# A change to a kernel

A Trainium2 kernel in raw Bass. Each change is traced through the code before it is run; then its result is given, and at the end why.

## The inputs

From the reference program:

~~~python
D_MODEL = 1024
BATCH = 1
SEQ = 256
DEPTH = 1
HEAD_DIM = 64
Q_BLOCK = 128
RMS_EPS = 1e-6
NEG_INF = -1e30
FORCE_SCORE = 1e9
N_BUCKETS = 32
BUCKET_EXACT = 16
BUCKET_MAX_DIST = 2048
A_HEADS = 4
A_CMP_LEN = 32
A_CMP_STRIDE = 16
A_PHI_HIDDEN = 128
A_SEL_BLOCK = 64
A_SEL_TOPK = 16
A_WINDOW = 512
B_GROUPS = ((128, 1), (512, 4), (2048, 16))
B_HEADS_PER_GROUP = 2
B_HEADS = B_HEADS_PER_GROUP * len(B_GROUPS)
C_HEADS = 4
D_HEADS = 4
D_Q_LORA = 256
D_KV_LORA = 128
D_NOPE = 64
D_ROPE = 32
D_VDIM = 64
ROPE_THETA = 10000.0
D_FF = 2816
FFN_CONV_WIDTH = 3
N_BRANCHES = 4
IN_SPLITS = (
    A_HEADS * HEAD_DIM,
    6 * HEAD_DIM,
    3 * A_HEADS,
    3 * B_HEADS * HEAD_DIM,
    3 * C_HEADS * HEAD_DIM,
    C_HEADS,
    D_Q_LORA,
    D_KV_LORA,
    D_ROPE,
)
D_IN = sum(IN_SPLITS)
A_OUT = A_HEADS * HEAD_DIM
B_OUT = B_HEADS_PER_GROUP * HEAD_DIM
C_OUT = C_HEADS * HEAD_DIM
D_OUT = D_HEADS * D_VDIM
DEPTH_2 = 2
CHUNK = 64
N_MEM = 256
EPS = 1e-6
IDX_HEADS = 8
def setup_inputs(seed=0):
    out = dict(first_inputs(seed))
    for name, value in second_inputs(seed + 1).items():
        if name != "x":
            out[name + "_2"] = value
    return out
def setup_inputs(seed=0):
    import zlib
    import numpy as np
    out = dict(_drawn_inputs(seed))
    spreads = {}
    factors = {'mla_q_norm': 3.219,
     'l0_ffn1_norm_2': 7.658,
     'l0_mix_norm_2': 3.895,
     'l0_a_q_norm_2': 8.0,
     'l0_a_k_norm_2': 8.0,
     'l0_idx_k_norm_2': 6.261,
     'l0_b_q_norm_2': 8.0,
     'l0_b_k_norm_2': 8.0,
     'l0_b_lq1_2': 8.0,
     'l0_b_lk1_2': 8.0,
     'l0_b_lq2_2': 21.416,
     'l0_b_subln_2': 8.0,
     'l0_mem_norm_2': 8.0,
     'l0_mem_src_norm_2': 8.0,
     'l0_mem_q_norm_2': 8.0,
     'l0_mem_k_norm_2': 8.0,
     'l0_ffn2_norm_2': 8.0,
     'l1_ffn1_norm_2': 8.0,
     'l1_mix_norm_2': 8.0,
     'l1_c_q_norm_2': 8.0,
     'l1_c_k_norm_2': 8.0,
     'l1_c_rel_bias_2': 4.272,
     'l1_mem_norm_2': 8.0,
     'l1_mem_src_norm_2': 8.0,
     'l1_mem_q_norm_2': 8.0,
     'l1_mem_k_norm_2': 8.0,
     'l1_ffn2_norm_2': 32.293,
     'l0_b_lk2_2': 8.0}
    for name, (base, spread) in spreads.items():
        noise = np.random.default_rng([zlib.crc32(name.encode()), seed]).standard_normal(out[name].shape)
        drawn = base * np.exp(spread * noise) if base else spread * noise
        out[name] = jnp.asarray(drawn.astype(out[name].dtype))
    for name, factor in factors.items():
        out[name] = (out[name] * factor).astype(out[name].dtype)
    return out
~~~

## The kernel

This version passes the check below. Parts that the changes do not touch are left out, as marked.

~~~python
import math
import numpy as np
import concourse.bass as bass
from concourse import mybir
F32 = mybir.dt.float32
F32R = mybir.dt.float32r
ACT = mybir.ActivationFunctionType
ALU = mybir.AluOpType
AX = mybir.AxisListType
P = 128
S = 256
NB = S // P
D = 1024
KT = D // P
DH = 64
FF = 2816
FT = FF // P
EPS = 1e-6
NEG = -1e30
TAKEN = -3e38
HALF = 512
# ... lines 22 to 24 left out
TOE = 384
# ... lines 26 to 37 left out
class Columns:
    def __init__(self, **widths):
        self.at, self.n = {}, 0
        for name, w in widths.items():
            self.at[name] = (self.n, w)
            self.n += w
# ... lines 44 to 48 left out
PARAM = Columns(mla_q=2, mla_kv=1, a_q=1, a_k=1, idx_k=1, b_q=1, b_k=1, subln=1, c_q=1, c_k=1,
                mq0=1, mk0=1, mq1=1, mk1=1, conv_w=3 * 2 * FT, conv_b=2 * FT, cmp_pos=32,
                gains=14 * KT, w2k=P, w2v=DH, lam=4 * DH, f_bias=4, rel=10, t5=12)
ROWS = ["attn_pre", "ffn_pre", "attn_post", "ffn_post", "l0_ffn1", "l0_mix", "l0_src", "l0_mem", "l0_ffn2",
# ... lines 53 to 84 left out
class Matrix:
    def __init__(self, first, count, width):
        self.first, self.count, self.width = first, count, width
        self.per = SLOT // width
        self.slots = -(-count // self.per)
    def slot(self, i):
        return self.first + i // self.per
# ... lines 92 to 95 left out
def by_chunk(w, width, chunks=None):
# ... lines 97 to 102 left out
def first_in_columns():
    h64 = lambda base, i: list(range(base + 64 * i, base + 64 * i + 64))
    a_q, kv, b, c = 0, 256, 652, 1804
# ... lines 106 to 115 left out
    rows = (h64(kv, 3) + h64(kv, 5) + list(range(640, 652)) + list(range(b + 768, b + 1152))
            + list(range(c + 512, c + 768)) + list(range(2572, 2576)) + list(range(2576, 2992)))
# ... lines 118 to 122 left out
def stream_plan():
    plan = [("in_t", 15 * KT, P), ("in_n", 3 * KT, HALF), ("mla", 3, HALF), ("phi", 32, P)]
    for i in range(4):
        plan += [(f"gate{i}", 2 * KT, HALF), (f"branch{i}", 2 if i == 1 else 4, HALF)]
    plan += [("w_o", 2 * KT, HALF), ("up", FT * 2 * KT, P), ("down", 2 * FT, HALF)]
# ... lines 128 to 137 stand in the diff
        out[name] = Matrix(first, count, width)
        first += out[name].slots
    return out, first
def pack_stream(x):
    plan, slots = stream_plan()
# ... lines 143 to 147 left out
    tiles, rows = first_in_columns()
# ... lines 149 to 160 left out
    for layer in range(2):
# ... lines 162 to 172 left out
            pieces["even_out"] = by_tile(g("w_out"), HALF)
        else:
            pieces["odd"] = by_chunk(g("w_in"), HALF)
            pieces["odd_out"] = by_tile(g("w_out"), HALF)
    for name, m in plan.items():
        assert len(pieces[name]) == m.count, name
        for i, piece in enumerate(pieces[name]):
# ... lines 180 to 192 left out
    for layer in range(2):
# ... lines 194 to 212 left out
def pack_band_bias(x):
    table = x["l1_c_rel_bias_2"]
    return np.ascontiguousarray(table[511 - np.arange(TOE)].T)
NAMES = ["squares_ready", "sums_ready", "means_ready", "roots_ready", "rows_scaled", "tiles_turned",
         "turned_by_act", "turned_by_dve", "highs_ready", "banks_filled", "drained_by_act", "drained_by_dve",
# ... lines 218 to 224 stand in the diff
    def __call__(self, instruction):
        self.n += 1
        instruction.then_inc(self.sem, 1)
        self.engine.wait_ge(self.sem, self.n)
class Core:
    def __init__(self, nc, stream):
        self.nc = nc
        self.plan, self.slots = stream_plan()
# ... lines 233 to 243 left out
        self.xh = t("xh", [P, KT, S], F32R)
        self.xl = t("xl", [P, KT, S], F32R)
# ... lines 246 to 252 left out
        turned = self.top
# ... lines 254 to 267 left out
        self.gain = t("gain", [P, 2, D])
        self.inv = t("inv", [P, 8])
# ... lines 270 to 272 left out
        self.param = t("param", [P, PARAM.n])
# ... lines 274 to 278 left out
        self.ident = CONST(self.const, "ident")
        self.products = self.u[:, 1, 2600:3368].rearrange("p (b g h d) -> p b g h d", b=NB, g=3, h=2)
        self.bank = [nc.alloc_psum_tensor(f"bank{i}", [P, HALF], F32) for i in range(8)]
        sem = nc.alloc_semaphore
# ... lines 283 to 289 stand in the diff
    def tile(self, name, shape, dtype=F32):
        size = int(np.prod(shape[1:])) * 4
        out = self.nc.alloc_sbuf_tensor_at(name, shape, dtype, offset=self.top)
# ... lines 293 to 297 left out
    def split_high(self, act, last):
        for n in range(self.act_next, min(last + LEAD, self.slots - 1) + 1):
            act.wait_ge(self.slot_loaded[n % RING], 16 * (n // RING + 1))
            act.activation(self.high[:, n % RING, :], self.raw[:, n % RING, :], ACT.Copy).then_inc(self.high_split, 1)
            self.act_next = n + 1
    def split_low(self, dve, last):
        for n in range(self.dve_next, min(last + LEAD, self.slots - 1) + 1):
            dve.wait_ge(self.high_split, n + 1)
            if n in self.unsplit:
                dve.drain().then_inc(self.low_split, 1)
                self.dve_next = n + 1
                continue
            dve.tensor_tensor(self.low[:, n % RING, :], self.raw[:, n % RING, :],
                              self.high[:, n % RING, :].bitcast(F32), ALU.subtract).then_inc(self.low_split, 1)
            self.dve_next = n + 1
    def piece(self, pe, m, i, width=None):
        if i % m.per == 0:
            pe.wait_ge(self.low_split, m.slot(i) + 1)
        at, r = m.offset(i), m.slot(i) % RING
        cut = slice(at, at + (width or m.width))
        return self.high[:, r, cut], self.low[:, r, cut]
    def release(self, instruction, m, i):
        if m.ends_slot(i):
            instruction.then_inc(self.slot_used, 1)
    def finish_output(self, instruction, m, i, s):
        instruction.then_inc(self.slot_used if m.ends_slot(i) else s["banks_filled"], 1)
    def wait_output(self, engine, m, i, s, others):
        if m.ends_slot(i):
            engine.wait_ge(self.slot_used, m.slot(i) + 1)
        else:
            engine.wait_ge(s["banks_filled"], others)
def mm3(pe, out, left, right, start, stop):
    (lh, ll), (rh, rl) = left, right
    pe.matmul(out, lh, rh, start=start, stop=False)
    pe.matmul(out, lh, rl, start=False, stop=False)
    return pe.matmul(out, ll, rh, start=False, stop=stop)
def mm(pe, out, left, right, start, stop):
    return pe.matmul(out, left, right, start=start, stop=stop)
# ... lines 336 to 338 left out
class Stage:
    def __init__(self, core):
        self.core = core
    def tensor(self, pe, s):
        pass
    def scalar(self, act, s):
        pass
    def vector(self, dve, s):
        pass
    def gpsimd(self, pool, s):
        pass
class Setup(Stage):
    def __init__(self, core, dram):
        super().__init__(core)
        self.dram = dram
        self.table = core.u[:, 0, 0:TABLE.n]
    def loads(self):
        c, dram = self.core, self.dram
        return [(c.const[:, :], dram["const"]), (c.param[:, :], dram["param"]), (self.table, dram["table"]),
                (c.h[:, :, :], dram["x"].rearrange("(b p) d -> p b d", p=P))]
    def tensor(self, pe, s):
        c = self.core
        pe.wait_ge(c.first_loaded, 16 * len(self.loads()))
        mm(pe, c.bank[0][0:10, 0:TOE], PARAM(c.param, "rel")[0:32], TABLE(self.table, "hot_rel")[0:32],
           True, True).then_inc(s["out_ready"], 1)
        mm(pe, c.bank[1][0:12, 0:TOE], PARAM(c.param, "t5")[0:32], TABLE(self.table, "hot_t5")[0:32],
           True, True).then_inc(s["out_ready"], 1)
    def scalar(self, act, s):
        self.core.split_high(act, 0)
    def vector(self, dve, s):
        c = self.core
        c.split_low(dve, 0)
        dve.wait_ge(s["out_ready"], 2)
        dve.tensor_tensor(c.small_rows[0:10, 0, :], c.bank[0][0:10, 0:TOE], TABLE(self.table, "rel_mask")[0:10],
                          ALU.add).then_inc(s["out_taken"], 1)
        dve.tensor_copy(c.small_rows[0:12, 1, :], c.bank[1][0:12, 0:TOE]).then_inc(s["out_taken"], 1)
class Loads:
    def __init__(self, *pairs):
        self.pairs = pairs
    def start(self, core, pool):
        for dst, src in self.pairs:
            pool.dma_start(dst, src).then_inc(core.loaded, 16)
            core.loads += 1
    def finish(self, core, pool):
        pool.wait_ge(core.loaded, 16 * core.loads)
# ... lines 384 to 388 left out
class Turn(Stage):
    def __init__(self, core, batches, base=0):
        super().__init__(core)
        self.base, self.batches = base, []
# ... lines 393 to 410 left out
        return sum(engine in b for b in self.by[:g + 1])
# ... lines 412 to 414 left out
        for g, need, sources, width, kind, dst, gain in self.batches[n][1]:
# ... lines 416 to 425 left out
    def square_rows(self, act, s, n):
        c = self.core
        segments, _, cols = self.batches[n]
        for i, src, factor, at in segments:
# ... lines 430 to 433 left out
            act.activation(sq, src, ACT.Square).then_inc(s["squares_ready"], 1)
# ... lines 435 to 438 left out
        for g, need, sources, width, kind, dst, gain in self.batches[n][1]:
# ... lines 440 to 452 left out
        for i, src, factor, at in segments:
# ... lines 454 to 459 left out
        for i, src, factor, at in segments:
# ... lines 461 to 467 left out
        for i, src, factor, at in segments:
# ... lines 469 to 475 left out
        for g, need, sources, width, kind, dst, gain in self.batches[n][1]:
# ... lines 477 to 492 left out
    def tensor(self, pe, s):
        for n in range(len(self.batches)):
            self.turn_rows(pe, s, n)
    def scalar(self, act, s):
        for n in range(len(self.batches)):
            self.square_rows(act, s, n)
            self.copy_high(act, s, n)
    def vector(self, dve, s):
        step = Steps(dve, s["dve_step"])
        for n in range(len(self.batches)):
            self.scale_rows(dve, s, n, step)
            self.copy_low(dve, s, n)
class Source:
    def __init__(self, core, rows, dst, tiles=KT, gain=None, norm=False, base=2):
        self.core, self.rows, self.dst, self.tiles, self.norm = core, rows, dst, tiles, norm
        self.banks = {0: (0, 1, 2, 3), 4: (4, 5, 6, 7), 2: (4, 5, 6, 7, 2, 3)}[base]
        n = ROWS.index(gain) * KT if gain else None
        self.gain = PARAM(core.param, "gains")[:, n:n + KT] if gain else None
    def bank(self, k):
        return self.core.bank[self.banks[k % len(self.banks)]][:, 0:S]
    def tensor(self, pe, s, first=0, end=KT):
        for k in range(first, min(end, self.tiles)):
            if k >= len(self.banks):
                pe.wait_ge(s["low_turned"], k - len(self.banks) + 1)
            for b in range(NB):
                last = pe.transpose(self.bank(k)[:, b * P:(b + 1) * P], self.rows[:, b, k * P:(k + 1) * P],
                                    self.core.ident)
            last.then_inc(s["rows_turned"], 1)
# ... lines 521 to 557 left out
        dve.tensor_scalar(c.inv[:, 0:2], c.inv[:, 0:2], 1.0 / D, EPS, ALU.mult, ALU.add).then_inc(s["norm_means"], 1)
# ... lines 559 to 561 left out
        dve.tensor_scalar(c.inv[:, 4:6], c.inv[:, 2:4], factor, None, ALU.mult).then_inc(s["scaled_ready"], 1)
# ... lines 563 to 568 left out
        dve.tensor_copy(c.inv_row[:, :], c.bank[7][:, 0:S]).then_inc(s["row_ready"], 1)
        dve.wait_ge(s["row_ready"], 1)
class ProjectTurned(Stage):
    def __init__(self, core, name, tiles, source, dram, loads):
        super().__init__(core)
        self.dram = dram
        self.m, self.tiles, self.source, self.loads = core.plan[name], tiles, source, loads
        self.last = [(t + 1) * KT - 1 for t in range(tiles)]
        self.others = [sum(not self.m.ends_slot(i) for i in self.last[:t + 1]) for t in range(tiles)]
    def gpsimd(self, pool, s):
        c = self.core
        for rows, n, heads in (("rel_rows", 0, 10), ("t5_rows", 1, 12)):
            pool.dma_start(self.dram[rows], c.small_rows[0:heads, n, :]).then_inc(c.bounced, 16)
        pool.wait_ge(c.bounced, 32)
        self.loads.start(c, pool)
        self.loads.finish(c, pool)
# ... lines 585 to 599 left out
    def scalar(self, act, s):
        self.source.scalar(act, s)
        self.core.split_high(act, self.m.slot(self.last[-1]))
    def vector(self, dve, s):
        c = self.core
        self.source.vector(dve, s, row=True)
        for t in range(self.tiles):
            c.split_low(dve, self.m.slot(self.last[t]))
            if t == 0:
                self.source.take_row(dve, s)
            c.wait_output(dve, self.m, self.last[t], s, self.others[t])
            dve.tensor_tensor(c.t[:, t, :], c.bank[t % 4][:, 0:S], c.inv_row[:, :], ALU.mult)\
               .then_inc(s["drained_by_dve"], 1)
class Project(Stage):
    def __init__(self, core, x, jobs, loads=None, source=None, scale=False, batches=None,
                 masked=0):
        super().__init__(core)
        self.masked = masked
        self.source, self.scale = source, scale
        self.x, self.jobs, self.loads = x, jobs, loads
        self.turn = Turn(core, batches or [None] * len(jobs), base=4)
        ends = [j[0].ends_slot(j[1] + len(j[2]) - 1) for j in jobs]
        self.others = [sum(not e for e in ends[:n + 1]) for n in range(len(jobs))]
    def gpsimd(self, pool, s):
        if self.masked:
            pool.memset(self.core.bias[0:DH, 0:self.masked, S - DH:S], NEG)
        if self.loads:
            self.loads.start(self.core, pool)
            self.loads.finish(self.core, pool)
# ... lines 629 to 633 left out
        xh, xl = self.x
        if self.source:
            self.source.tensor(pe, s)
        for n, (m, i0, kts, width, dst) in enumerate(self.jobs):
# ... lines 638 to 662 left out
        for n, (m, i0, kts, width, dst) in enumerate(self.jobs):
# ... lines 664 to 675 left out
        step = Steps(dve, s["dve_step"])
        if self.source:
            self.source.vector(dve, s)
        for n, (m, i0, kts, width, dst) in enumerate(self.jobs):
# ... lines 680 to 694 left out
    def __init__(self, core, name, x, kts, factor=1.0, gain=None, loads=None, source=None):
        super().__init__(core)
        self.source = source
        self.m, self.x, self.kts, self.factor, self.gain, self.loads = core.plan[name], x, kts, factor, gain, loads
    def gpsimd(self, pool, s):
        if self.loads:
            self.loads.start(self.core, pool)
            self.loads.finish(self.core, pool)
    def tensor(self, pe, s):
        c, m = self.core, self.m
        xh, xl = self.x
# ... lines 706 to 742 left out
        step = Steps(dve, s["sum_step"])
# ... lines 744 to 762 left out
class Ffn(Residual):
    def __init__(self, core, up, down, source, factor=1.0, gain=None, conv=False, loads=None):
        super().__init__(core, down, (core.hh, core.hl), FT, factor, gain, loads)
        self.up, self.conv, self.rows = core.plan[up], conv, source
        work = core.square[:, :, :].rearrange("p a b -> p (a b)")
        part = lambda at, n, w: work[:, at:at + n * w].rearrange("p (n w) -> p n w", n=n)
        self.product = part(0, 2, S)
        self.silu = part(2 * S, 3, S)
        self.mixed = part(2 * S, 3, HALF)
        self.scaled_in = part(2 * S + 3 * HALF, 2, HALF)
# ... lines 773 to 793 left out
    def scalar(self, act, s):
# ... lines 795 to 800 left out
        for step in range(FT + 1 + late):
# ... lines 802 to 818 left out
            if 0 <= step - late - 1 < FT:
                f = step - late - 1
                act.wait_ge(s["gates_ready"], f + 1)
                act.activation(c.hh[:, f, :], self.product[:, f % 2, :], ACT.Copy).then_inc(s["highs_ready"], 1)
        Residual.scalar(self, act, s)
    def vector(self, dve, s):
        c = self.core
        self.rows.vector(dve, s, self.factor, row=True)
# ... lines 827 to 830 left out
        for step in range(FT + 2 + late):
            if step < FT:
                f = step
                dve.wait_ge(c.slot_used, self.up.first + f + 1)
# ... lines 835 to 845 left out
                else:
                    if f >= 3:
                        dve.wait_ge(s["gates_ready"], f - 2)
                    dve.tensor_tensor(self.silu[:, f % 3, :], ps[:, 0:S], row, ALU.mult).then_inc(s["convolved"], 1)
            if self.conv and 0 <= step - 1 < FT:
                f = step - 1
                dve.wait_ge(s["scores_ready"], f + 1)
                for j in (1, 0):
                    back = 2 - j
                    for part, col in ((0, f), (1, FT + f)):
                        if j == 0:
                            dve.wait_ge(s["dve_step"], 2 * f + 1 + part)
# ... lines 858 to 864 left out
            if 0 <= step - late - 1 < FT:
# ... lines 866 to 871 left out
                dve.tensor_tensor(self.product[:, f % 2, :], gate, value, ALU.mult).then_inc(s["gates_ready"], 1)
# ... lines 873 to 880 left out
class Merge(Stage):
    TILES = ((0, 1), (2,), (3, 4), (5, 6))
    def __init__(self, core):
        super().__init__(core)
        self.source = Source(core, core.o, (core.oh, core.ol), 7, base=4)
# ... lines 886 to 916 left out
    def scalar(self, act, s):
        c = self.core
        for n in range(4):
            gate = c.plan[f"gate{n}"]
            for half in range(2):
# ... lines 922 to 928 left out
                act.wait_ge(c.slot_used, gate.first + 2 * half + 2)
                for b in range(NB):
# ... lines 931 to 933 left out
                    act.activation(c.square[:, q // 2, (q % 2) * HALF:(q % 2 + 1) * HALF], c.bank[q][:, :],
                                   ACT.Sigmoid, scale=c.inv[:, 2 + b:3 + b]).then_inc(s["gates_ready"], 1)
    def vector(self, dve, s):
        c = self.core
        step = Steps(dve, s["dve_step"])
        for n in range(4):
            gate = c.plan[f"gate{n}"]
            for half in range(2):
# ... lines 942 to 946 left out
                if half == 0:
                    c.split_low(dve, gate.first + gate.slots)
                    dve.wait_ge(c.slot_used, gate.first + gate.slots + 1)
                for b in range(NB):
# ... lines 951 to 954 left out
                    if n == 0:
                        dve.tensor_tensor(out, g, c.bank[4 + q][:, :], ALU.mult).then_inc(s["out_taken"], 1)
                    else:
# ... lines 958 to 972 stand in the diff
            self.loads.start(self.core, pool)
            self.loads.finish(self.core, pool)
# ... lines 975 to 977 left out
        bank = self.core.bank[self.SCORE_BANKS[i % 3]]
        return bank[:, :].rearrange("p (n k) -> p n k", n=2)[:, 0:u.n, 0:u.nk]
    def tensor(self, pe, s):
        c, units = self.core, self.units
        def score(i):
            u = units[i]
            if i >= 3:
                pe.wait_ge(s["logits_ready" if units[i - 3].bias is not None else "probs_ready"], i - 2)
# ... lines 986 to 989 left out
        def turn(i):
# ... lines 991 to 1014 left out
        for i in range(len(units) + 1):
            if i < len(units):
                turn(i)
            if i + 3 < len(units):
# ... lines 1019 to 1024 stand in the diff
        def exp(i):
            u = units[i]
            act.wait_ge(s["logits_ready"], i + 1)
            if i >= 4:
                act.wait_ge(s["probs_turned"], i - 3)
            for j in range(u.n):
                dst = c.prob[:, i % 4, j, 0:u.nk]
                src, scale = (dst, 1.0) if u.bias is not None else (self.scores(i)[:, j, :], u.scale)
                col = u.cols.start + j * (u.cols.step or 1)
                last = act.activation(dst, src, ACT.Exp, bias=c.nmax[:, col:col + 1],
                                      scale=scale, accum_out=c.den[:, col:col + 1])
            last.then_inc(s["probs_ready"], 1)
        exp(0)
        for i, u in enumerate(units):
# ... lines 1039 to 1041 left out
            if i >= 2:
                act.wait_ge(s["out_ready"], i - 1)
            size, tiles = u.parts[0], u.n * len(u.parts)
# ... lines 1045 to 1050 stand in the diff
        def logits(i):
            u = units[i]
            dve.wait_ge(s["scores_ready"], i + 1)
# ... lines 1054 to 1075 left out
        for i in range(len(units) + 2):
            if i + 2 < len(units):
                logits(i + 2)
            if self.select and i < 8 and i % 2 == 0:
# ... lines 1080 to 1085 stand in the diff
        step(dve.reciprocal(r, core.den[:, u.cols]))
        if factor is not None:
            step(dve.tensor_tensor(r, r, factor, ALU.mult))
        if not add:
            return dve.tensor_tensor(dst, ps, r.unsqueeze(2).to_broadcast([P, u.n, u.dv]), ALU.mult)
        for j in range(u.n):
            col = u.cols.start + j * (u.cols.step or 1)
            last = dve.scalar_tensor_tensor(dst[:, j, :], ps[:, j, :], core.rden[:, col:col + 1], dst[:, j, :],
# ... lines 1094 to 1098 left out
class Compress(Stage):
    def __init__(self, core):
# ... lines 1101 to 1122 left out
    def tensor(self, pe, s):
# ... lines 1124 to 1130 left out
        mm(pe, c.bank[2][:, 4:8], upto, self.lf[:, 1, :], False, True).then_inc(s["scores_ready"], 1)
# ... lines 1132 to 1140 left out
        mm(pe, c.bank[6][0:16, 0:DH], self.g[:, 1, :], PARAM(c.param, "w2v"), True, True).then_inc(s["out_ready"], 1)
    def scalar(self, act, s):
        c = self.core
        step = Steps(act, s["act_step"])
        act.wait_ge(s["sums_ready"], 1)
        step(act.activation(self.t2, self.t1, ACT.Abs))
        step(act.activation(self.t2, self.t2, ACT.Exp, scale=-1.0))
# ... lines 1148 to 1152 left out
        act.wait_ge(c.slot_used, self.m.first + self.m.slots)
        act.activation(self.g, c.bank[0][:, 0:32].rearrange("p (a c) -> p a c", a=2), ACT.Gelu_apprx_tanh)\
           .then_inc(s["gates_ready"], 1)
    def vector(self, dve, s):
        c = self.core
        step = Steps(dve, s["dve_step"])
        step(dve.memset(c.xn[:, 1, :], 0.0))
        for rows, at in ((slice(0, DH), 0), (slice(DH, P), 16)):
            tok = c.t[rows, 4, :].rearrange("p (c l) -> p l c", l=16)
            pos = PARAM(c.param, "cmp_pos")[rows]
            for part in range(2):
                cut = slice(16 * part, 16 * part + 16)
                last = dve.tensor_tensor(self.x[rows, cut, at:at + 15], tok[:, :, part:part + 15],
# ... lines 1166 to 1168 left out
        for b in range(NB):
            last = dve.tensor_tensor(self.t1[:, b, :], c.u[:, b, 780:784], bias, ALU.add)
# ... lines 1171 to 1195 left out
class Rope(Turn):
    def __init__(self, core, groups, q, kv, rope, k):
        super().__init__(core, [((), groups)])
        self.q, self.kv, self.rope, self.k = q, kv, rope, k
    def vector(self, dve, s):
        c = self.core
        step = Steps(dve, s["dve_step"])
        for b in range(NB):
# ... lines 1204 to 1207 left out
            kv = self.kv(b).rearrange("p (h d) -> p h d", h=4)
# ... lines 1209 to 1222 left out
class Dilated(Stage):
    def __init__(self, core, kept_products, base):
# ... lines 1225 to 1234 left out
    def scalar(self, act, s):
        act.wait_ge(s["inputs_ready"], 1)
        for b in range(NB):
            last = act.activation(self.e[:, b], self.e[:, b], ACT.Exp)
        last.then_inc(s["probs_ready"], 1)
    def vector(self, dve, s):
        step = Steps(dve, s["dve_step"])
# ... lines 1242 to 1244 left out
        for g in range(3):
            last = dve.tensor_tensor(e[:, :, g], m, nm[:, :, g], ALU.subtract)
# ... lines 1247 to 1254 left out
        for g in range(3):
            last = dve.tensor_tensor(e[:, :, g], e[:, :, g], total, ALU.mult)
        step(last)
        for b in range(NB):
            x = self.products[:, b].rearrange("p g h d -> p (g h) d")
            w = e[:, b].rearrange("p g h -> p (g h)").unsqueeze(2).to_broadcast([P, 6, DH])
            last = dve.tensor_tensor(self.t[:, b].rearrange("p g h d -> p (g h) d"), x, w, ALU.mult)
# ... lines 1262 to 1266 left out
class Select(Stage):
    def __init__(self, core, q, k, weights):
        super().__init__(core)
        self.q, self.k, self.weights = q, k, weights
        c = core
        self.relu = c.square[:, 0, :].rearrange("p (n j k) -> p n j k", n=2, j=2)
        self.score = c.xn[:, 1, 0:HALF].rearrange("p (b k) -> p b k", b=NB)
        self.best = c.xn[:, 1, HALF:HALF + 16].rearrange("p (b k) -> p b k", b=NB)
        self.w = c.square[:, 2, 0:16].rearrange("p (b h) -> p b h", b=NB)
        self.units = [(b, pair) for b in range(NB) for pair in ((0, 2), (1, 3), (4, 6), (5, 7))]
    def tensor(self, pe, s):
        c = self.core
        for i, (b, pair) in enumerate(self.units):
            nk = (b + 1) * P
            if i >= 2:
                pe.wait_ge(s["probs_ready"], i - 1)
            for j, h in enumerate(pair):
                last = mm(pe, c.bank[i % 2][:, j * S:j * S + nk], self.q(h)[:, b * P:(b + 1) * P],
                          self.k(h)[:, 0:nk], True, True)
            last.then_inc(s["scores_ready"], 1)
    def scalar(self, act, s):
        c = self.core
        for i, (b, pair) in enumerate(self.units):
            nk = (b + 1) * P
            act.wait_ge(s["scores_ready"], i + 1)
            if i >= 2:
                act.wait_ge(s["out_taken"], i - 1)
# ... lines 1294 to 1299 stand in the diff
        for b in range(NB):
            step(dve.tensor_scalar(self.w[:, b, :], self.weights(b), 8 ** -0.5, None, ALU.mult))
        for i, (b, pair) in enumerate(self.units):
            nk = (b + 1) * P
            dve.wait_ge(s["probs_ready"], i + 1)
            for j, h in enumerate(pair):
# ... lines 1306 to 1308 left out
                else:
                    m = dve.scalar_tensor_tensor(score, r, w, score, ALU.mult, ALU.add)
                    if j == 0:
                        step(m)
            m.then_inc(s["out_taken"], 1)
# ... lines 1314 to 1319 stand in the diff
        nk = (b + 1) * P
        score = self.score[:, b, 0:nk]
        if quarter == 0:
            step(dve.memset(score[0:DH, nk - DH:nk], NEG))
        for n in range(TOP_K // 8 // 4):
            step(dve.max(self.best[:, b, :], score))
            step(dve.match_replace(score, self.best[:, b, :], score, TAKEN))
# ... lines 1327 to 1332 stand in the diff
        lam = PARAM(c.param, "lam").rearrange("p (n d) -> p n d", n=4)
        for n in range(2):
            step(dve.tensor_tensor(c.square[:, 0, n * DH:(n + 1) * DH], lam[:, 2 * n, :], lam[:, 2 * n + 1, :], ALU.mult))
        dve.tensor_reduce(c.small[:, 144:146], c.square[:, 0, 0:2 * DH].rearrange("p (n d) -> p n d", n=2),
                          AX.X, ALU.add).then_inc(s["sums_ready"], 1)
# ... lines 1338 to 1341 left out
    def scalar(self, act, s):
        c = self.core
        act.wait_ge(s["sums_ready"], 1)
        act.activation(c.small[:, 146:148], c.small[:, 144:146], ACT.Exp).then_inc(s["probs_ready"], 1)
LAMBDA_INIT = 0.8 - 0.6 * math.exp(0.0)
class Store(Stage):
    def __init__(self, core, out):
        super().__init__(core)
        self.out = out
    def gpsimd(self, pool, s):
        c = self.core
        pool.dma_start(self.out, c.h[:, :, :]).then_inc(c.stored, 16)
        pool.wait_ge(c.stored, 16)
def half(tile, h, cols=slice(None)):
    return tile[(h % 2) * DH:(h % 2 + 1) * DH, h // 2, cols]
def block_cut(b):
    return slice(b * P, (b + 1) * P)
def first_units(c, compress):
    units = []
    rel = c.bias
    pairs = ((0, 2), (1, 3))
    for b in range(NB):
        nk, parts = (b + 1) * P, [P] * (b + 1)
        keys, qs = slice(0, nk), block_cut(b)
        for pair in pairs:
# ... lines 1367 to 1382 left out
    for b in range(NB):
        nk, parts = (b + 1) * P, [P] * (b + 1)
        keys, qs = slice(0, nk), block_cut(b)
# ... lines 1386 to 1394 left out
    at = base + 12
    for b in range(NB):
        nk, parts = (b + 1) * P, [P] * (b + 1)
        keys, qs = slice(0, nk), block_cut(b)
        for pair in pairs:
# ... lines 1400 to 1406 left out
        for pair in ((0, 1), (2, 3)):
            heads = slice(pair[0], pair[0] + 2)
            v = [[c.u[:, t, 1584 + h * P + DH:1584 + (h + 1) * P] for t in range(b + 1)] for h in pair]
            dst = c.o[:, b, 640:896].rearrange("p (h d) -> p h d", d=DH)[:, heads, :]
            mask = CONST(c.const, "causal")[:, S - nk:S].unsqueeze(1).to_broadcast([P, 2, nk])
            units.append(Unit([c.t[0:96, 15 + h, qs] for h in pair], [c.t[0:96, 19 + h, keys] for h in pair], v, parts,
# ... lines 1413 to 1422 stand in the diff
    return segments, groups
def turn_groups(rows, tiles, dst, gain, need, t0, cut):
    return [(need, [rows[:, (q + j) * P:(q + j + 1) * P] for j in range(min(4, tiles - q))], P, "f32",
# ... lines 1426 to 1447 stand in the diff
    turned = (c.oh, c.ol)
    out.append(Residual(c, f"wo{layer}", turned, heads, source=Source(c, c.o, turned, heads, base=0)))
    return out
def out_turn(c, tiles, gain=None, segments=()):
# ... lines 1452 to 1462 left out
def first_mixer(c, dram):
    x, u = (c.xh, c.xl), c.u
    segments, groups = [], []
    for b in range(NB):
        q, kv = u[:, b, 784:1040], u[:, b, 1040:1168]
        segments += [(q.unsqueeze(1), 1.0), (kv.unsqueeze(1), 1.0)]
        for tile, rows, g in ((0, q[:, 0:P], "mla_q"), (1, q[:, P:2 * P], "mla_q"), (2, kv, "mla_kv")):
            col = PARAM(c.param, g)[:, tile % 2:tile % 2 + 1]
            cut = (slice(None), slice(tile, tile + 1), block_cut(b))
            groups.append((2 * b + (2 if tile == 2 else 1), [rows], P, "pair", (c.latent_h[cut], c.latent_l[cut]), col))
# ... lines 1473 to 1475 left out
    st = [ProjectTurned(c, "in_t", 15, Source(c, c.h, x, gain="attn_pre", norm=True), dram,
                        Loads(spread(dram["rel_rows"], dram["rel_wide"]))),
          Project(c, x, jobs,
                  Loads((c.bias[:, 0:10, :], toeplitz(dram["rel_wide"], 10)),
                        (c.gain[:, 0, :], dram_row(dram, "attn_post")), (c.gain[:, 1, :], dram_row(dram, "ffn_post"))),
                  scale=True, batches=[None, (segments, groups), None])]
    m = c.plan["mla"]
    turned = []
    for b in range(NB):
        for n, at in enumerate((1200, 2096)):
# ... lines 1486 to 1493 left out
    units, base = first_units(c, compress)
# ... lines 1495 to 1499 left out
def even_mixer(c, dram):
# ... lines 1501 to 1504 left out
    batches = [head_batch(c, 3584, P, 12, "idx_k"), head_batch(c, 0, HALF, 0, "a_q"), head_batch(c, HALF, HALF, 4, "a_k"),
               head_batch(c, 2 * HALF, HALF, 8, None), head_batch(c, 3 * HALF, HALF, 13, "b_q"),
               head_batch(c, 4 * HALF, HALF, 17, "b_k"), None, None]
    st = [Project(c, x, jobs, source=Source(c, c.h, x, gain="l0_mix", norm=True), scale=True, batches=batches,
# ... lines 1509 to 1515 stand in the diff
        keys, qs = slice(0, nk), block_cut(b)
        for pair in ((0, 1), (2, 3)):
            for part in range(2):
                at, heads = 2 * len(units), slice(pair[0], pair[0] + 2)
# ... lines 1520 to 1525 left out
    for b in range(NB):
        nk, parts = (b + 1) * P, [P] * (b + 1)
        keys, qs = slice(0, nk), block_cut(b)
        for pair in ((0, 2), (1, 3), (4, 6), (5, 7)):
            at, heads = 2 * len(units), slice(pair[0], pair[1] + 1, 2)
            dst = c.o[:, b, 0:HALF].rearrange("p (h d) -> p h d", d=DH)[:, heads, :]
            v = [[u[:, k, 2560 + h * DH:2560 + (h + 1) * DH] for k in range(b + 1)] for h in pair]
# ... lines 1533 to 1539 stand in the diff
def odd_mixer(c, dram):
    x, u, t, m = (c.xh, c.xl), c.u, c.t, c.plan["odd"]
    batches = [head_batch(c, n * HALF, HALF, 4 * n, "c_q" if n < 2 else "c_k") for n in range(4)] + [None, None]
    st = [Project(c, x, [(m, n * KT, range(KT), HALF, [u[:, b, n * HALF:(n + 1) * HALF] for b in range(NB)])
                         for n in range(6)], source=Source(c, c.h, x, gain="l1_mix", norm=True), scale=True,
                  batches=batches, masked=16)]
    units = []
    for b in range(NB):
        nk, parts = (b + 1) * P, [P] * (b + 1)
        keys, qs = slice(0, nk), block_cut(b)
        for q in range(4):
            for r in range(2):
                pair = (4 * q + r, 4 * q + r + 2)
                at, heads = 2 * len(units), slice(pair[0], pair[1] + 1, 2)
                dst = c.o[:, b, :].rearrange("p (h d) -> p h d", d=DH)[:, heads, :]
                v = [[u[:, k, 2 * D + h * DH:2 * D + (h + 1) * DH] for k in range(b + 1)] for h in pair]
                units.append(Unit([half(t, h, qs) for h in pair], [half(t[:, 8:16, :], h, keys) for h in pair], v,
                                  parts, DH ** -0.5, DH, scaled(c, dst), slice(at, at + 2), c.bias[:, heads, S - nk:S]))
    st.append(Attention(c, units, fill=16))
# ... lines 1559 to 1565 stand in the diff
    st += [Ffn(c, "up", "down", rows("ffn_pre"), gain=c.gain[:, 1, :], conv=True,
               loads=Loads((c.bias[:, 0:12, :], toeplitz(dram["t5_wide"], 12))))]
    for layer in range(2):
        l = f"l{layer}"
# ... lines 1570 to 1579 stand in the diff
        st.append(Ffn(c, f"up2_{layer}", f"down2_{layer}", rows(l + "_ffn2"), factor=0.5, loads=Loads(*after)))
    st.append(Store(c, out.rearrange("a (b p) d -> p (a b) d", p=P)))
    return st
def program(nc, dram, out):
    core = Core(nc, dram["stream"])
# ... lines 1585 to 1589 left out
        engine.nop(nofuse=True)
    with nc.Block() as block:
# ... lines 1592 to 1615 left out
        def _(sp):
            for dst, src in stages[0].loads():
                sp.dma_start(dst, src).then_inc(core.first_loaded, 16)
            for n in range(core.act_next):
                if n >= RING:
                    sp.wait_ge(core.slot_used, n - RING + 1)
                sp.dma_start(core.raw[:, n % RING, :], core.stream[n]).then_inc(core.slot_loaded[n % RING], 16)
def kernel(**inputs):
# ... lines 1624 to 1632 left out
    dram = {k: nc.dram_tensor(k + "_dram", v.shape, F32, kind="ExternalInput").ap() for k, v in arrays.items()}
    for name, heads in (("rel_rows", 10), ("t5_rows", 12)):
        dram[name] = nc.dram_tensor(name + "_dram", (heads, TOE), F32, kind="Internal").ap()
    for name, heads in (("rel_wide", 10), ("t5_wide", 12), ("band_wide", 16)):
        dram[name] = nc.dram_tensor(name + "_dram", (heads, P, TOE), F32, kind="Internal").ap()
# ... lines 1638 to 1641 left out
~~~

## The check

Each version is built for the chip and then run in the instruction-level simulator with its race detector on. The run must end, and the outputs must be finite and agree with the reference within bounds. A version can fail by a data race, a semaphore race, a deadlock, NaN or inf, wrong values, a read of memory that it has not written, or a refusal by the build. The simulator fills memory that was never written with NaN and refuses most reads of bytes that still belong to an earlier tile. The race detector takes semaphore waits and drains, with what follows from them, as order. Queue order serves between TensorE's matmuls and transposes, except in the row-tile case below; on another engine it does not order a compute instruction's write after an earlier compute instruction's read, whatever the distance. It also counts as data races, when nothing orders them, two engines on one PSUM bank and 32-partition quadrant, reads included; two matmuls from different row tiles of one tiling mode into one bank and quadrant; and two Pool instructions in which different Q7 cores both read or both write the same 16 partitions, the cores being counted from each operand's start partition. A wait on an engine's compute instruction covers its earlier compute instructions. Most reads of SBUF or PSUM bytes last written under another tensor's name are refused, padding included.

## Change 1, to the kernel above

~~~diff
--- before.py
+++ after.py
@@ -128,10 +128,11 @@
     for layer in range(2):
         plan += [(f"up1_{layer}", FT * 2 * KT, P), (f"down1_{layer}", 2 * FT, HALF)]
         if layer == 0:
-            plan += [("even_tail", KT, S), ("even", 7 * KT, HALF), ("even_out", 2 * KT, HALF)]
+            plan += [("even_tail", KT, S), ("even", 7 * KT, HALF), ("wkv0", 2 * KT, HALF), ("wkv1", 2 * KT, HALF),
+                     ("even_out", 2 * KT, HALF)]
         else:
             plan += [("odd", 6 * KT, HALF), ("odd_out", 2 * KT, HALF)]
-        plan += [(f"wq{layer}", KT, HALF), (f"wkv{layer}", 2 * KT, HALF), (f"wo{layer}", 8, HALF)]
+        plan += [(f"wq{layer}", KT, HALF), (f"wo{layer}", 8, HALF)]
         plan += [(f"up2_{layer}", FT * 2 * KT, P), (f"down2_{layer}", 2 * FT, HALF)]
     out, first = {}, 0
     for name, count, width in plan:
@@ -218,7 +219,8 @@
          "gates_ready", "hidden_ready", "convolved", "scores_ready", "logits_ready", "probs_ready",
          "probs_turned", "probs_copied", "out_ready", "out_taken", "inputs_ready", "partial_ready",
          "act_step", "dve_step", "sum_step", "rows_turned", "high_turned", "low_turned", "norm_squares",
-         "norm_means", "norm_roots", "inverse_ready", "wide_ready", "wide_turned", "row_ready", "scaled_ready"]
+         "norm_means", "norm_roots", "inverse_ready", "wide_ready", "wide_turned", "row_ready", "scaled_ready",
+         "mem_turned", "mem_high", "mem_low", "mem_filled", "mem_stored"]
 class Steps:
     def __init__(self, engine, sem):
         self.engine, self.sem, self.n = engine, sem, 0
@@ -283,7 +285,7 @@
         self.slot_loaded = [sem(f"slot_loaded{i}") for i in range(RING)]
         self.high_split, self.low_split, self.slot_used = sem("high_split"), sem("low_split"), sem("slot_used")
         self.stage_done, self.loaded, self.stored = sem("stage_done"), sem("loaded"), sem("stored")
-        self.bounced, self.first_loaded = sem("bounced"), sem("first_loaded")
+        self.bounced, self.first_loaded, self.mem_loaded = sem("bounced"), sem("first_loaded"), sem("mem_loaded")
         self.sets = [{n: sem(f"{n}_{'even' if i == 0 else 'odd'}") for n in NAMES} for i in range(2)]
         self.act_next = self.dve_next = 0
         self.loads = 0
@@ -958,15 +960,100 @@
                         dve.wait_ge(s["out_taken"], 4 * n + q)
                         step(dve.tensor_tensor(c.square[:, 2, 0:HALF], g, c.bank[4 + q][:, :], ALU.mult))
                         dve.tensor_tensor(out, out, c.square[:, 2, 0:HALF], ALU.add).then_inc(s["out_taken"], 1)
+class MemoryFill:
+    BANK = 7
+    TURN_WEIGHT = 4
+    def __init__(self, core, units):
+        self.core = core
+        self.steps = []
+        for layer in range(2):
+            for k in range(0, KT, 2):
+                self.steps.append(("turn", layer, k, 0, 0))
+            for n in range(2):
+                for b in range(NB):
+                    for k in range(KT):
+                        self.steps.append(("mm", layer, k, n, b))
+        weights = np.cumsum([self.TURN_WEIGHT if step[0] == "turn" else 1 for step in self.steps])
+        self.cuts = [0] + [int(np.searchsorted(weights, weights[-1] * (i + 1) / units, side="right"))
+                           for i in range(units)]
+    def part(self, i):
+        return self.steps[self.cuts[i]:self.cuts[i + 1]]
+    def half_bank(self, k):
+        return self.core.bank[self.BANK][:, (k % 2) * S:(k % 2 + 1) * S]
+    def turns(self, layer, k):
+        return (KT * layer + k) // 2
+    def gain(self, layer, k):
+        n = ROWS.index(f"l{layer}_src") * KT + k
+        return PARAM(self.core.param, "gains")[:, n:n + 1]
+    def tensor(self, pe, s, i):
+        c = self.core
+        for kind, layer, k, n, b in self.part(i):
+            if kind == "turn":
+                if k:
+                    pe.wait_ge(s["mem_low"], KT * layer + k)
+                elif layer:
+                    pe.wait_ge(s["mem_stored"], 4 * layer)
+                for tile in (k, k + 1):
+                    for block in range(NB):
+                        last = pe.transpose(self.half_bank(tile)[:, block_cut(block)],
+                                            memory_rows(c)[:, block, tile * P:(tile + 1) * P], c.ident)
+                last.then_inc(s["mem_turned"], 1)
+                continue
+            m, group = c.plan[f"wkv{layer}"], 4 * layer + 2 * n + b
+            if k == 0:
+                pe.wait_ge(s["mem_low"], KT * (layer + 1))
+                if group:
+                    pe.wait_ge(s["mem_stored"], group)
+            w = c.piece(pe, m, n * KT + k)
+            last = mm3(pe, c.bank[self.BANK][:, :], (c.xh[:, k, block_cut(b)], c.xl[:, k, block_cut(b)]), w,
+                       k == 0, k == KT - 1)
+            if b == NB - 1:
+                c.release(last, m, n * KT + k)
+            elif k == KT - 1:
+                last.then_inc(s["mem_filled"], 1)
+    def scalar(self, act, s, i):
+        c = self.core
+        for kind, layer, k, n, b in self.part(i):
+            if kind == "turn":
+                act.wait_ge(s["mem_turned"], self.turns(layer, k) + 1)
+                for tile in (k, k + 1):
+                    act.activation(c.xh[:, tile, :], self.half_bank(tile), ACT.Copy, scale=self.gain(layer, tile))\
+                       .then_inc(s["mem_high"], 1)
+                continue
+            m = c.plan[f"wkv{layer}"]
+            c.split_high(act, m.slot(n * KT + k))
+            if k < KT - 1:
+                continue
+            if b == NB - 1:
+                act.wait_ge(c.slot_used, m.slot(n * KT + k) + 1)
+            else:
+                act.wait_ge(s["mem_filled"], 2 * layer + n + 1)
+            act.activation(memory_kv(c, layer)[:, b, n * HALF:(n + 1) * HALF], c.bank[self.BANK][:, :], ACT.Copy,
+                           scale=c.inv[:, 6 + b:7 + b]).then_inc(s["mem_stored"], 1)
+    def vector(self, dve, s, i):
+        c = self.core
+        for kind, layer, k, n, b in self.part(i):
+            if kind == "turn":
+                dve.wait_ge(s["mem_high"], KT * layer + k + 2)
+                for tile in (k, k + 1):
+                    dve.scalar_tensor_tensor(c.xl[:, tile, :], self.half_bank(tile), self.gain(layer, tile),
+                                             c.xh[:, tile, :].bitcast(F32), ALU.mult, ALU.subtract)\
+                       .then_inc(s["mem_low"], 1)
+            else:
+                c.split_low(dve, c.plan[f"wkv{layer}"].slot(n * KT + k))
+def memory_rows(c):
+    return c.u[:, :, 0:D]
+def memory_kv(c, layer):
+    return c.gain if layer else c.u[:, :, D:2 * D]
 class Unit:
     def __init__(self, q, k, v, parts, scale, dv, finish, cols, bias=None, minus=False, extra=None):
         self.q, self.k, self.v, self.parts, self.scale, self.dv = q, k, v, parts, scale, dv
         self.finish, self.cols, self.bias, self.minus, self.extra = finish, cols, bias, minus, extra
         self.n, self.nk = len(q), sum(parts)
 class Attention(Stage):
-    def __init__(self, core, units, select=None, loads=None, fill=0):
+    def __init__(self, core, units, select=None, loads=None, fill=0, filler=None):
         super().__init__(core)
-        self.fill = fill
+        self.fill, self.filler = fill, filler
         self.units, self.select, self.loads = units, select, loads
     def gpsimd(self, pool, s):
         if self.loads:
@@ -1019,6 +1106,8 @@
                 score(i + 3)
             if i:
                 value(i - 1)
+            if self.filler and i < len(units):
+                self.filler.tensor(pe, s, i)
     def scalar(self, act, s):
         c, units = self.core, self.units
         c.split_high(act, -LEAD)
@@ -1045,6 +1134,8 @@
             act.activation(c.prob_t[0:size, i % 2, 0:tiles, :],
                            c.bank[2 + i % 2][0:size, 0:tiles * P].rearrange("p (n q) -> p n q", q=P),
                            ACT.Copy).then_inc(s["probs_copied"], 1)
+            if self.filler:
+                self.filler.scalar(act, s, i)
     def vector(self, dve, s):
         c, units = self.core, self.units
         step = Steps(dve, s["dve_step"])
@@ -1080,6 +1171,8 @@
                 self.select.search(dve, step, 4 + i // 2)
             if i >= 2:
                 finish(i - 2)
+            if self.filler and i < len(units):
+                self.filler.vector(dve, s, i)
 def scaled(core, dst, factor=None, add=False):
     def finish(dve, step, u, ps):
         r = core.rden[:, u.cols]
@@ -1294,6 +1387,12 @@
             ps = c.bank[i % 2][:, :].rearrange("p (j k) -> p j k", j=2)[:, :, 0:nk]
             act.activation(self.relu[:, i % 2, :, 0:nk], ps, ACT.Relu, scale=DH ** -0.5)\
                .then_inc(s["probs_ready"], 1)
+        act.wait_ge(c.mem_loaded, 16)
+        for b in range(NB):
+            act.activation(c.u[:, b, D:2 * D], memory_rows(c)[:, b, :], ACT.Square, accum_out=c.inv[:, 6 + b:7 + b])\
+               .then_inc(s["norm_squares"], 1)
+        act.wait_ge(s["norm_means"], 1)
+        act.activation(c.inv[:, 6:8], c.inv[:, 6:8], ACT.Sqrt).then_inc(s["norm_roots"], 1)
     def vector(self, dve, s):
         c = self.core
         step = Steps(dve, s["dve_step"])
@@ -1314,6 +1413,10 @@
             dve.wait_ge(s["out_taken"], i + 1)
             if b == 1:
                 self.search(dve, step, i % 4)
+        dve.wait_ge(s["norm_squares"], NB)
+        dve.tensor_scalar(c.inv[:, 6:8], c.inv[:, 6:8], 1.0 / D, EPS, ALU.mult, ALU.add).then_inc(s["norm_means"], 1)
+        dve.wait_ge(s["norm_roots"], 1)
+        dve.reciprocal(c.inv[:, 6:8], c.inv[:, 6:8])
     def search(self, dve, step, part):
         c = self.core
         b, quarter = part // 4, part % 4
@@ -1327,6 +1430,12 @@
         if quarter == 3:
             step(dve.tensor_scalar(c.taken[:, b, 0:nk], score, TAKEN, NEG, ALU.not_equal, ALU.mult))
 class Lambda(Stage):
+    def __init__(self, core, mem):
+        super().__init__(core)
+        self.mem = mem
+    def gpsimd(self, pool, s):
+        c = self.core
+        pool.dma_start(memory_rows(c), self.mem).then_inc(c.mem_loaded, 16)
     def vector(self, dve, s):
         c = self.core
         step = Steps(dve, s["dve_step"])
@@ -1413,10 +1522,10 @@
                               96 ** -0.5, DH, scaled(c, dst), slice(at, at + 2), mask))
             at += 2
     return units, base
-def head_batch(c, at, width, t0, gain, head=DH):
+def head_batch(c, at, width, t0, gain, head=DH, source=None):
     segments, groups = [], []
     for b in range(NB):
-        rows = c.u[:, b, at:at + width]
+        rows = (c.u if source is None else source)[:, b, at:at + width]
         if gain:
             segments.append((rows.rearrange("p (h d) -> p h d", d=head), 1.0))
         groups += turn_groups(rows, width // P, c.t, PARAM(c.param, gain) if gain else None, len(segments), t0, block_cut(b))
@@ -1426,22 +1535,19 @@
              dst[:, t0 + q:t0 + min(q + 4, tiles), cut], gain) for q in range(0, tiles, 4)]
 def memory_stages(c, layer):
     u, t, heads = c.u, c.t, 4
-    wkv, wq, wo = c.plan[f"wkv{layer}"], c.plan[f"wq{layer}"], c.plan[f"wo{layer}"]
-    mem = c.u[:, :, 2048:3072]
+    wq, kv = c.plan[f"wq{layer}"], memory_kv(c, layer)
     x = (c.xh, c.xl)
-    keys, queries = head_batch(c, 0, HALF, 0, f"mk{layer}", P), head_batch(c, D, HALF, 4, f"mq{layer}", P)
+    keys = head_batch(c, 0, HALF, 0, f"mk{layer}", P, kv)
+    queries = head_batch(c, 2 * D, HALF, 4, f"mq{layer}", P)
     both = (keys[0] + queries[0], keys[1] + [(g[0] + NB, *g[1:]) for g in queries[1]])
-    out = [Project(c, x, [(wq, 0, range(KT), HALF, [u[:, b, D:D + HALF] for b in range(NB)])],
-                   source=Source(c, c.h, x, gain=f"l{layer}_mem", norm=True), scale=True),
-           Project(c, x, [(wkv, n * KT, range(KT), HALF, [u[:, b, n * HALF:(n + 1) * HALF] for b in range(NB)])
-                          for n in range(2)], source=Source(c, mem, x, gain=f"l{layer}_src", norm=True), scale=True,
-                   batches=[both, None])]
+    out = [Project(c, x, [(wq, 0, range(KT), HALF, [u[:, b, 2 * D:2 * D + HALF] for b in range(NB)])],
+                   source=Source(c, c.h, x, gain=f"l{layer}_mem", norm=True), scale=True, batches=[both])]
     units = []
     for b in range(NB):
         for pair in ((0, 1), (2, 3)):
             at = 2 * len(units)
             dst = c.o[:, b, 0:HALF].rearrange("p (h d) -> p h d", h=heads)[:, pair[0]:pair[0] + 2, :]
-            v = [[u[:, k, HALF + h * P:HALF + (h + 1) * P] for k in range(NB)] for h in pair]
+            v = [[kv[:, k, HALF + h * P:HALF + (h + 1) * P] for k in range(NB)] for h in pair]
             units.append(Unit([t[:, 4 + h, block_cut(b)] for h in pair], [t[:, h, :] for h in pair], v, [P, P],
                               P ** -0.5, P, scaled(c, dst), slice(at, at + 2)))
     out.append(Attention(c, units))
@@ -1509,7 +1615,7 @@
                   masked=12)]
     select = (Select(c, lambda h: half(t[:, 8:12, :], h), lambda h: t[(h % 2) * DH:(h % 2 + 1) * DH, 12, :],
                      lambda b: u[:, b, 3712:3720]))
-    st += [Lambda(c), select]
+    st += [Lambda(c, dram["mem"].rearrange("(b p) d -> p b d", p=P)), select]
     units = []
     for b in range(NB):
         nk, parts = (b + 1) * P, [P] * (b + 1)
@@ -1533,7 +1639,7 @@
             units.append(Unit([half(t, h, qs) for h in pair], [half(t[:, 4:8, :], h, keys) for h in pair], v, parts,
                               DH ** -0.5, DH, scaled(c, dst), slice(at, at + 2), c.bias[:, heads, S - nk:S],
                               extra=c.taken[:, b, 0:nk].unsqueeze(1).to_broadcast([P, 2, nk])))
-    st.append(Attention(c, units, select))
+    st.append(Attention(c, units, select, filler=MemoryFill(c, len(units))))
     norms = [(c.o[:, b, HALF:D].rearrange("p (h d) -> p h d", d=P), 1.0 - LAMBDA_INIT) for b in range(NB)]
     st.append(out_turn(c, 8, PARAM(c.param, "subln"), norms))
     return st
@@ -1559,7 +1665,6 @@
     return st
 def stages_of(c, dram, out):
     x, turned = (c.xh, c.xl), (c.oh, c.ol)
-    mem = dram["mem"].rearrange("(b p) d -> p b d", p=P)
     rows = lambda gain: Source(c, c.h, x, gain=gain, norm=True)
     st = [Setup(c, dram)]
     st += first_mixer(c, dram)
@@ -1570,10 +1675,10 @@
         st.append(Ffn(c, f"up1_{layer}", f"down1_{layer}", rows(l + "_ffn1"), factor=0.5))
         if layer == 0:
             st += even_mixer(c, dram)
-            st.append(Residual(c, "even_out", turned, KT, loads=Loads((c.u[:, :, 2048:3072], mem))))
+            st.append(Residual(c, "even_out", turned, KT))
         else:
             st += odd_mixer(c, dram)
-            st.append(Residual(c, "odd_out", turned, KT, loads=Loads((c.u[:, :, 2048:3072], mem)),
+            st.append(Residual(c, "odd_out", turned, KT,
                                source=Source(c, c.o, turned, base=0)))
         st += memory_stages(c, layer)
         after = [(c.bias[:, 0:16, :], toeplitz(dram["band_wide"], 16))] if layer == 0 else []
~~~

### Trace

1. Hunks in order.
- Plan: `wkv0`, `wkv1` move between `even` and `even_out`; slot numbers shift.
- `NAMES` gains five names per set; `mem_loaded` is added.
- `MemoryFill`: bank 7, `xh`/`xl`, `inv[:, 6:8]`, `u[:, :, 0:D]`, `u[:, :, D:2D]`, `gain`.
- `Attention` calls the filler on PE, ACT and DVE per unit.
- `Select` gains a norm of the memory rows: `norm_squares`, `norm_means`, `norm_roots`.
- `Lambda.gpsimd` loads `mem` into `u[:, :, 0:D]`.
- `head_batch` takes a source; `memory_stages` keeps one `Project`, queries at `u[2D:2D+HALF]`.
- The two `mem` loads on the `Residual` stages are removed.

2. Semaphores. The old `NAMES` has 12 printed names in its first two lines, then 4+2, 6, 7 and 7 in the diff context: 6+6+6+6+7+7 = 38. With five more, 2 x 43 = 86, plus `RING` and nine others. The Trainium skill, "Trainium Architecture — The Big Picture", gives 256 per core; some of them are reserved, and the count fits. No SBUF tile is added.

3. The `mem` load. Does `u[:, :, 0:1024]` still hold live data when `Lambda` writes it? In `even_mixer` columns 0..511 are `a_q` and 512..1023 `a_k`, turned into `t` inside `Project`; the units read `half(t, h, qs)` and `half(t[:, 4:8, :], h, keys)`. The printed values sit at 2560 and the weights at 3712. The reader is `act.wait_ge(c.mem_loaded, 16)` in `Select`, one DMA on its own semaphore. PE's later transposes follow that wait through the stage boundary. The boundary code (lines 1585 to 1589 and 1592 to 1615) is left out.

4. The `Select` norm. ACT writes junk squares to `u[:, b, 1024:2048]`, the index-query and `b_q` columns, already turned into `t[8:12]` and `t[13:17]`. `accum_out` goes to `inv[:, 6]` and `inv[:, 7]` of the `[P, 8]` tile, `norm_squares` reaches 2. DVE `wait_ge(norm_squares, NB)`, then `norm_means` 1; ACT Sqrt, `norm_roots` 1; DVE `wait_ge(norm_roots, 1)` then the reciprocal. Each in-place step follows a semaphore. The reciprocal carries no increment and is read by ACT in `Attention`, behind chains through DVE's later `mem_low` increments: ACT's store waits on `mem_filled`, which follows PE's `wait_ge(mem_low, 8)`, and a wait on a DVE instruction covers its earlier ones.

5. Cuts. Per layer 4 turns x 4 + 32 = 48, total 96. Units: 2 x 2 x 2 + 2 x 4 = 16, so 6 per unit. Cumulative weights 4, 8, 12, 16, 17...: `cuts` = 0, 1, 3, 6, 12, ...; unit 7 ends at weight 48, index 36; unit 15 ends at index 72. All steps are issued once.

6. Turns on bank 7. Layer 0, k=0: no wait, tiles 0 and 1 into the two halves, `mem_turned` 1. ACT waits 1, writes `xh[0]`, `xh[1]`, `mem_high` 2. DVE waits `0+0+2` = 2, so both ACT reads of the bank end before DVE reads it; `mem_low` 2. k=2: PE waits `mem_low >= 2`, ACT `turns(0,2)+1` = 2, DVE 4. k=6: PE 6, ACT 4, DVE 8. Layer 1, k=0: PE waits `mem_stored >= 4`, ACT 5, DVE 10; k=6: PE 14, ACT 8, DVE 16. Overwriting `xh[0]` at layer 1 follows `mem_turned` 5, a later PE instruction than every layer-0 matmul that read it.

7. Does attention also use bank 7? `prob_t` uses banks 2 and 3; `SCORE_BANKS` and the value banks are left out. Three score banks, two and two make seven, which leaves one, but the printed lines do not name it.

8. Matmul groups. Group 0: waits `mem_low >= 8`, after the last DVE read. k=7, b=0 increments `mem_filled` 1; ACT waits `2*0+0+1`. Group 1 (b=1) waits `mem_stored >= 1`; its k=7 piece is index 7. The printed `gate.first + 2 * half + 2` shows two slots per eight pieces of width `HALF`, so `per` = 4 and index 7 ends a slot; ACT waits `slot_used >= slot+1`. Group 6 waits `mem_stored >= 6`, `mem_filled` 4 = 2+1+1. Group 4 waits 16 and 4. Attention matmuls between steps of an open group go to other banks, subject to step 7.

9. Ring. Group b=0 needs two slots and releases neither until b=1, so `RING` must hold two slots. The `LEAD` prefetch is the finer point: ACT's `split_high(slot)` blocks on slot+`LEAD`, loaded only after `slot_used >= n-RING+1`. During b=0 at the second slot f+1, slot f+1+`LEAD` needs slot f+1+`LEAD`-`RING` released, which holds if `RING >= LEAD+2`. Both constants are left out. The old `Project` and `Merge` use two slots for both blocks, but one after the other, with both blocks read from each piece. Slot order in the plan (`even`, `wkv0`, `wkv1`, `even_out`) matches use order, and releases come in order: indices 3, 7, 11, 15.

10. Cycles across engines. PE part i needs ACT and DVE parts up to i. ACT part i follows `exp` and the copy for unit i, which need PE's `turn(i)` and `out_ready >= i-1`, issued before PE part i; logits i+1 come from DVE trip i-1. DVE part i follows `logits(i+2)`, needing `score(i+2)` from PE trip i-1, and `finish(i-2)`. Within a part the order is the same on all engines. Part 1 holds turns 2 and 4: PE waits `mem_low` 2 from DVE part 0, then 4 from DVE part 1, fed by ACT part 1, fed by PE's turn 2. A group's k=7 in part j feeds ACT part j. ACT's `exp(i+1)` waits `probs_turned >= i-2`, long met. The chain closes without a loop in the printed lines.

11. Stores. `memory_kv(c, 0)` is `u[:, :, 1024:2048]`; ACT's write there follows its own junk squares across a stage boundary. Does attention read those columns? The `b` values (lines 1520 to 1525) are left out; the `None, None` batches put value columns from 2560 upward, after `b_k` at 2048..2559. `c.gain` is `[P, 2, D]`, last loaded for `attn_post` and `ffn_post`, used before layer 0; the layer-1 `Ffn` and `Residual` calls pass no gain, so layer-1 keys and values survive until `memory_stages(c, 1)`. Whether `gain` or `u` alias other tiles is in lines 246 to 267, left out.

12. Memory stage. Layer 0 reads `u[1024:2048]` after `out_turn` and `even_out`; queries land at 2048..2559, disjoint. Values at `kv[HALF + h*P]` match n=1. The scale by `inv[6+b]` is per token partition of block b, as the output rows are tokens. Whether `Turn` scales segments in place is not printed; keys are used once either way. `Source` uses `inv[0:6]` in printed lines, leaving 6:8 alone.

13. Weighing. No printed line yields a fault. The riskiest new access is PE's write into bank 7 against ACT and DVE reads, closed by the waits of steps 6 and 8, among them `pe.wait_ge(s["mem_low"], KT * layer + k)`, `pe.wait_ge(s["mem_stored"], group)` and `dve.wait_ge(s["mem_high"], KT * layer + k + 2)`. Residual risk lies in bank 7's use by attention, `RING` against `LEAD`, and aliasing of `gain`. The forecast is a pass.

Verdict before the run: it passes the check (chance of passing: 66 in 100).

### Result

The version passed the check. It also gave the right result on a Trainium2 chip.

## Why change 1 passed

A near version failed with a data race:

~~~text
PsumBankConflict: PSUM bank conflict (core 0): Activation READ(bank7) and the earlier PE WRITE(bank7) both use PSUM bank 7, partitions 0-31, and nothing orders them: the earlier instruction is PE instruction #4579 and engine Activation is only synchronized with PE instructions through #4577.
Prior Instruction I-5204 :  PE Matmult out=[dt.float32@bank7_set+384:[[512, 128], [1, 128]]] in=[dt.float32@const_75_set:[[736, 128], [1, 128]], dt.float32@u_55_set+3848:[[7440, 128], [1, 128]]] start_tensor_calc=True stop_tensor_calc=True is_transpose=True tile_size=(128, 128) tile_position=(0, 0)  update:S[mem_turned_odd]++1
[cut]
~~~

From that version to this one:

~~~diff
--- before.py
+++ after.py
@@ -963,10 +963,10 @@
 class MemoryFill:
     BANK = 7
-    TURN_WEIGHT = 2
+    TURN_WEIGHT = 4
     def __init__(self, core, units):
         self.core = core
         self.steps = []
         for layer in range(2):
-            for k in range(KT):
+            for k in range(0, KT, 2):
                 self.steps.append(("turn", layer, k, 0, 0))
             for n in range(2):
@@ -981,4 +981,6 @@
     def half_bank(self, k):
         return self.core.bank[self.BANK][:, (k % 2) * S:(k % 2 + 1) * S]
+    def turns(self, layer, k):
+        return (KT * layer + k) // 2
     def gain(self, layer, k):
         n = ROWS.index(f"l{layer}_src") * KT + k
@@ -988,11 +990,12 @@
         for kind, layer, k, n, b in self.part(i):
             if kind == "turn":
-                if k >= 2:
-                    pe.wait_ge(s["mem_low"], KT * layer + k - 1)
-                elif layer and k == 0:
+                if k:
+                    pe.wait_ge(s["mem_low"], KT * layer + k)
+                elif layer:
                     pe.wait_ge(s["mem_stored"], 4 * layer)
-                for block in range(NB):
-                    last = pe.transpose(self.half_bank(k)[:, block_cut(block)], memory_rows(c)[:, block, k * P:(k + 1) * P],
-                                        c.ident)
+                for tile in (k, k + 1):
+                    for block in range(NB):
+                        last = pe.transpose(self.half_bank(tile)[:, block_cut(block)],
+                                            memory_rows(c)[:, block, tile * P:(tile + 1) * P], c.ident)
                 last.then_inc(s["mem_turned"], 1)
                 continue
@@ -1013,7 +1016,8 @@
         for kind, layer, k, n, b in self.part(i):
             if kind == "turn":
-                act.wait_ge(s["mem_turned"], KT * layer + k + 1)
-                act.activation(c.xh[:, k, :], self.half_bank(k), ACT.Copy, scale=self.gain(layer, k))\
-                   .then_inc(s["mem_high"], 1)
+                act.wait_ge(s["mem_turned"], self.turns(layer, k) + 1)
+                for tile in (k, k + 1):
+                    act.activation(c.xh[:, tile, :], self.half_bank(tile), ACT.Copy, scale=self.gain(layer, tile))\
+                       .then_inc(s["mem_high"], 1)
                 continue
             m = c.plan[f"wkv{layer}"]
@@ -1031,7 +1035,9 @@
         for kind, layer, k, n, b in self.part(i):
             if kind == "turn":
-                dve.wait_ge(s["mem_high"], KT * layer + k + 1)
-                dve.scalar_tensor_tensor(c.xl[:, k, :], self.half_bank(k), self.gain(layer, k), c.xh[:, k, :].bitcast(F32),
-                                         ALU.mult, ALU.subtract).then_inc(s["mem_low"], 1)
+                dve.wait_ge(s["mem_high"], KT * layer + k + 2)
+                for tile in (k, k + 1):
+                    dve.scalar_tensor_tensor(c.xl[:, tile, :], self.half_bank(tile), self.gain(layer, tile),
+                                             c.xh[:, tile, :].bitcast(F32), ALU.mult, ALU.subtract)\
+                       .then_inc(s["mem_low"], 1)
             else:
                 c.split_low(dve, c.plan[f"wkv{layer}"].slot(n * KT + k))
~~~

The change holds because bank 7 is used by one engine at a time. `half_bank` splits the bank by columns only, so both halves cover the same partitions. The check's rule, matched by the Trainium skill's "PSUM — Partial Sum Buffer", counts two engines on one bank and quadrant as a conflict whatever the columns, reads included.

The near version treated the halves as a double buffer. Its PE waited on `mem_low` before a transpose only `if k >= 2`, so tile 1 was transposed with no wait, while ACT, after `mem_turned >= KT * layer + k + 1` = 1, read tile 0. The message fits: I-5204 writes `bank7_set+384`, the second block of the upper half, and increments `mem_turned_odd`; ACT is synchronized through #4577, two PE instructions before #4579, one tile of `NB` = 2 transposes. The reader is likely the copy into `xh[:, 0, :]`.

Here four transposes share one increment, so `act.wait_ge(s["mem_turned"], self.turns(layer, k) + 1)` covers both halves. `dve.wait_ge(s["mem_high"], KT * layer + k + 2)` puts DVE after both ACT reads, and `pe.wait_ge(s["mem_low"], KT * layer + k)` holds the next pair until both DVE reads end. The skill page reports wrong reads and error 1004 for such collisions; no chip result is given for the near version.

The trace in hindsight. Step 6 decided it; its wait values recount correctly, and step 13 named the right bank.

Step 2's count stands: the printed lines hold 6+6+6+6+7+7 = 38 names, so 2 x 43 = 86.

Step 9's "The old `Project` and `Merge` use two slots for both blocks" rested on loops left out. Steps 3, 7, 11 and 12 also rested on left-out lines, and said so. The pass settles, for this build, the doubts over attention's use of bank 7, `RING` against `LEAD`, and aliasing of `gain`.

To carry over. When filler work writes column halves of one PSUM bank in turn, check that PE's write to either half is ordered against every ACT and DVE read of the other, and ACT's reads against DVE's. Disjoint columns on the same partitions do not make a double buffer.
